# A change to a kernel

A Trainium2 kernel in raw Bass. Each change is traced through the code before it is run; then its result is given, and at the end why.

## The inputs

From the reference program:

~~~python
D_MODEL = 1024
BATCH = 1
SEQ = 128
DEPTH = 4
DEC_BATCH = 1
DEC_SEQ = 512
PAST_LEN = 128
GRID_W = 64
N_MIXERS = 3
N_ATTN_LAYERS = (DEPTH + 2) // 3
N_RWKV_LAYERS = (DEPTH + 1) // 3
N_POOL_LAYERS = DEPTH // 3
MLA_HEADS = 16
Q_LORA_RANK = 384
KV_LORA_RANK = 256
QK_NOPE_DIM = 64
QK_ROPE_DIM = 32
V_HEAD_DIM = 64
ROPE_THETA = 10000.0
Q_BLOCK = 128
RWKV_HEAD = 64
RWKV_HEADS = D_MODEL // RWKV_HEAD
DECAY_LORA = 64
AAA_LORA = 64
GATE_LORA = 128
RWKV_GN_EPS = 64e-5
POOL_WINDOWS = (2, 4, 8, 16)
POOL_GROUP = D_MODEL // len(POOL_WINDOWS)
D_FF = -(-8 * D_MODEL // (3 * 256)) * 256
ALPHA = (2 * DEPTH) ** 0.25
BETA = (8 * DEPTH) ** -0.25
LN_EPS = 1e-5
RMS_EPS = 1e-6
kernel_name = 'hybrid_mla_rwkv7_pool_diffusion_step'
~~~

The reference program's inputs, by name, type and shape:

~~~text
x_prompt: float32 [1, 128, 1024]
x_sample: float32 [1, 512, 1024]
cache_ckv: float32 [1, 2, 128, 256]
cache_kpe: float32 [1, 2, 128, 32]
state_wkv: float32 [1, 1, 2, 16, 64, 64]
c: float32 [1, 1024]
c_ctx: float32 [1024]
ada_w: float32 [4, 1024, 6144]
ada_b: float32 [4, 6144]
ln_g: float32 [4, 2, 1024]
ln_b: float32 [4, 2, 1024]
ffn_wg: float32 [4, 1024, 2816]
ffn_wu: float32 [4, 1024, 2816]
ffn_wd: float32 [4, 2816, 1024]
mla_wq_a: float32 [2, 1024, 384]
mla_q_norm: float32 [2, 384]
mla_wq_b: float32 [2, 384, 1536]
mla_wkv_a: float32 [2, 1024, 288]
mla_kv_norm: float32 [2, 256]
mla_wkv_b: float32 [2, 256, 2048]
mla_wo: float32 [2, 1024, 1024]
rwkv_mu: float32 [1, 6, 1024]
rwkv_wr: float32 [1, 1024, 1024]
rwkv_wk: float32 [1, 1024, 1024]
rwkv_wv: float32 [1, 1024, 1024]
rwkv_w0: float32 [1, 2, 1024]
rwkv_w1: float32 [1, 2, 1024, 64]
rwkv_w2: float32 [1, 2, 64, 1024]
rwkv_a0: float32 [1, 2, 1024]
rwkv_a1: float32 [1, 2, 1024, 64]
rwkv_a2: float32 [1, 2, 64, 1024]
rwkv_g1: float32 [1, 1024, 128]
rwkv_g2: float32 [1, 128, 1024]
rwkv_k_k: float32 [1, 1024]
rwkv_k_a: float32 [1, 1024]
rwkv_r_k: float32 [1, 16, 64]
rwkv_lnx_g: float32 [1, 1024]
rwkv_lnx_b: float32 [1, 1024]
rwkv_wo: float32 [1, 1024, 1024]
pool_w: float32 [1, 4, 256, 256]
pool_scale: float32 [1, 1024]
~~~

## The kernel

This version passes the check below. Parts that the changes do not touch are left out, as marked.

~~~python
from collections import namedtuple
from contextlib import ExitStack
import numpy as np
import concourse.bass as bass
from concourse import mybir
F32 = mybir.dt.float32
F32R = mybir.dt.float32r
U32 = mybir.dt.uint32
ALU = mybir.AluOpType
ACT = mybir.ActivationFunctionType
AX = mybir.AxisListType
P = 128
D = 1024
KD = D // P
TS, TP = 512, 128
T = TS + TP
HT = T // 2
DEPTH = 4
PAST = 128
GRID_W = 64
HEADS = 16
# ... lines 22 to 32 left out
KEYS = PAST + T
OUT_BUFFERS = 4
CH = 8
RAW, RS = 3, 4
MIXER = [i % 3 for i in range(DEPTH)]
ADA_SLOTS, ADA_SPLITS = 4, 3
ADA_UNITS = 24
# ... lines 40 to 47 stand in the diff
USED_BASE = [LATE_STEPS + _n for _n in UNIT_BASE]
RED_BASE = [ADA_LATE + _n // 2 for _n in UNIT_BASE]
_UP = {**{_f: (_f,) for _f in range(10)}, **{_f: (_f + 2,) for _f in range(12, 20)}}
# ... lines 51 to 60 left out
NC = T // CK
# ... lines 62 to 72 left out
C_MLA_IN, C_MLA_V, C_MLA_HEADS, C_OUT = 6, 2, HEADS // 2, KD
C_RWKV_LORA, C_RWKV_UP, C_RWKV_RKV = 3, 5, 24
C_POOL = 2
HEADS_AT = C_MLA_IN + C_MLA_V
HEADS_AHEAD = 2
BLOCKS = 10
C_FFN = (NF * 2 * KD + NF * KD) // CH
C_MIX = [C_MLA_IN + C_MLA_V + C_MLA_HEADS + C_OUT, C_RWKV_LORA + C_RWKV_UP + C_RWKV_RKV + C_OUT, C_POOL]
# ... lines 81 to 83 left out
NCHUNK = LAYER_BASE[-1]
# ... lines 85 to 118 left out
FILLS = (("z0", -2), ("z1", -2), ("A0", 2), ("A1", 2), ("A2", 2), ("bonus", 2), ("norm", 3), ("spread0", 3), ("spread1", 3),
         ("V", 1), ("W", 1), ("X", 1))
OPENING = {-1: (("A0", 2), ("A1", 2), ("A2", 2), ("V", 1), ("W", 1), ("X", 1)),
           0: (("norm", 2), ("bonus", 1), ("spread0", 2), ("spread1", 2),
               ("A0", 2), ("A1", 2), ("A2", 2), ("bonus", 2), ("norm", 3), ("spread0", 3), ("spread1", 3),
               ("V", 1), ("W", 1), ("X", 1))}
FILL = bank_fills()
MLA_IN = (3, 4, 5, 0, 1, 2)
# ... lines 127 to 169 left out
class Weights:
# ... lines 171 to 175 left out
    def leave(self, iters):
        i, per = self.loop
        assert self.tile - self.start == per * CH
        self.tile, self.loop = self.start + per * iters * CH, None
    def next(self, n=1):
        c, k = divmod(self.tile, CH)
# ... lines 182 to 192 left out
def build(nc, a, o):
    ctx = ExitStack()
    with ctx:
# ... lines 196 to 202 left out
        raw = sb("w_raw", [P, RAW, CH * P])
# ... lines 204 to 208 left out
        sc_c = sb("silu_c", [P, KD, 2])
# ... lines 210 to 235 left out
        ada_land = [sem(f"ada_land{i}") for i in range(ADA_SLOTS)]
        unit_land = [sem(f"unit_land{i}") for i in range(2)]
        unit_used, unit_red, unit_sum, late_used = sem("unit_used"), sem("unit_red"), sem("unit_sum"), sem("late_used")
        ada_mm, ada_row, ada_hi, ada_lo = sem("ada_mm"), sem("ada_row"), sem("ada_hi"), sem("ada_lo")
# ... lines 240 to 242 left out
        def scope(fill):
            m = M()
            with ExitStack() as st:
                fill(m, lambda n, s, dt=F32: sb(n, s, dt, st))
            return m
        def f_ada(m, g):
            m.rows = g("ada_rows", [4, 6 * D])
            m.hi, m.lo = ([g(f"ada_{n}{i}", [P, 4, 512], F32R) for i in range(ADA_SPLITS)] for n in ("hi", "lo"))
            m.ring = [g(f"ada_ring{i}", [P, 4, 512]) for i in range(ADA_SLOTS)]
        def f_late(m, g):
            g("late_gap0", [P, 5 * T])
            m.acc = [g("late_acc0", [P, 2, 512])]
            m.product = g("late_product", [P, 512])
# ... lines 256 to 261 stand in the diff
                m.t32 = g(f"f_t32{L}", [P, 2, T])
                m.part, m.owed = m.t32[:, 0, 0:ADA_UNITS // 2 * 32], m.t32[:, 1, 0:OWED // 2 * 32]
                m.sil, m.a32 = g(f"f_sil{L}", [P, 2, T]), g(f"f_a32{L}", [P, 2, T])
                m.ahi, m.alo = g(f"f_ahi{L}", [P, FHALF[0], T], F32R), g(f"f_alo{L}", [P, FHALF[0], T], F32R)
                m.unit = [g(f"f_unit{L}{i}", [P, 4, 512]) for i in range(2)]
                m.acc = g(f"f_acc{L}", [P, 2, 512])
            return f
        def f_ln(t):
            def f(m, g):
                g(f"ln_gap{t}", [P, (KD if t % 2 else 2 * KD) * T])
                m.X, m.S = g(f"ln_X{t}", [P, 3, T]), g(f"ln_S{t}", [P, 5, T])
                m.diag = [m.X[:, n, :] for n in range(2)]
            return f
        def f_mla(L):
            def f(m, g):
# ... lines 277 to 280 left out
                m.khi, m.klo = g(f"m_khi{L}", [P, 2, KEYS], F32R), g(f"m_klo{L}", [P, 2, KEYS], F32R)
                m.K = g(f"m_K{L}", [P, 2, KEYS])
                m.V = g(f"m_V{L}", [P, 6, D])
                with ExitStack() as e:
                    h = lambda n, s, dt=F32: sb(n, s, dt, e)
                    m.q32 = h(f"m_q32{L}", [P, 3, T])
                    m.c32 = h(f"m_c32{L}", [P, 2, KEYS])
# ... lines 288 to 293 left out
                m.O = g(f"m_O{L}", [P, T])
                m.diag = g(f"m_diag{L}", [P, BLOCKS, P])
                m.neg = g(f"m_neg{L}", [P, 2])
# ... lines 297 to 303 stand in the diff
            m.hset = [(g(f"r_hhi{i}", [P, KD, T], F32R), g(f"r_hlo{i}", [P, KD, T], F32R)) for i in range(2)]
            m.t32 = g("r_t32", [P, 2, T])
            m.xx = g("r_xx", [P, KD, T])
            m.o32 = g("r_o32", [P, OUT_BUFFERS, T])
            m.act32 = g("r_act", [P, T])
        def f_rwb(m, g):
# ... lines 310 to 313 left out
            flat = lambda t: t.rearrange("p a t -> p (a t)").rearrange("p (c a t) -> p c a t", c=NC, a=2)
            m.AR, m.BT, m.KT = ([None] * 3 for _ in range(3))
            m.AR[0] = [flat(x[:, 2 * d:2 * d + 2, :]) for d in range(2)]
# ... lines 317 to 366 left out
            m.hp = g("p_hp", [P, 2, T + 64])
            m.b = g("p_b", [P, 2, T + 64])
            m.cnt = g("p_cnt", [P, 4, T])
# ... lines 370 to 376 stand in the diff
        m_rwa, m_rwc, m_pool = scope(f_rwa), scope(f_rwc), scope(f_pool)
        r_d = nc.dram_tensor("r_scratch", (KD, P, T), F32, kind="Internal").ap()
        k_d = nc.dram_tensor("k_scratch", (KD, P, T), F32, kind="Internal").ap()
        v_d = nc.dram_tensor("v_scratch", (NCH, P, D), F32, kind="Internal").ap()
# ... lines 381 to 395 left out
        q_ln = uses("ln", dict(ksum=1, d=2, sh=KD - 2, sq=KD, cp=2, red=4, acc=2, tr=4, rd=1, var=1, sd=1, diag=2, bc=2, cen=KD, nrm=KD), 2 * DEPTH)
# ... lines 397 to 399 left out
        q_mla = dict(zip(m_mla, uses("mla", dict(
            tab=112, in_mm=6, in_ev=5, kr=1, st=2, rot=1, sums=2, v_mm=12, v_ev=12, head_mm=24, q_ev=16, sc=80, nmax=80, pexp=80, tr=80,
            pta=80, ptd=72, av=40, oev=16, diag=80, ohi=16, olo=16, cd=3, rsd=2, hi2=2, kc=1, klo=1, rec=40), len(m_mla))))
# ... lines 403 to 417 left out
        def _(sp):
# ... lines 419 to 424 left out
            def stream(first, last):
                n = first
                while n < last:
                    loops = (last - n) // RAW
                    if n >= RAW and n % RAW == 0 and loops > 1:
                        with sp.Fori(0, loops) as i:
                            for u in range(RAW):
                                chunk(u, n, a["w"][i * RAW + (n + u)], i * RAW + (n + u - RAW + 1))
                        n += loops * RAW
                    else:
                        chunk(n % RAW, n, a["w"][n], n - RAW + 1 if n >= RAW else None)
                        n += 1
            def pieces(first, order, n0=0, n1=None):
                for n, runs in enumerate(order[n0:n1], first + n0):
                    if n >= RAW:
                        sp.wait_ge(w_split, n - RAW + 1)
                    k = 0
                    for c, k0, count in runs:
                        sp.dma_start(raw[:, n % RAW, k * P:(k + count) * P], a["w"][first + c][:, k0 * P:(k0 + count) * P]
                                     ).then_inc(w_part[n % RAW] if k else w_land[n % RAW], 16)
                        k += count
            def heads(L):
# ... lines 447 to 463 left out
                def values(j):
# ... lines 465 to 470 left out
                    for h in range(2):
                        n0 = j * P + 64 * h
                        sp.dma_start(m.v[b][HALF[h], :, :], v_d.rearrange("c (f t) n -> t (c f) n", f=2)[:, :, n0:n0 + CK]).then_inc(q.ldv, 16)
                        sp.dma_start(m.S0[b][HALF[h], :, :], a["s0"][j][HALF[h], :, HALF[h]]).then_inc(q.ldv, 16)
# ... lines 475 to 498 left out
                def inverses_in(j):
# ... lines 500 to 502 left out
                    if j >= 1:
                        sp.wait_ge(q.emptied, FILL["X", j - 1])
# ... lines 505 to 514 left out
                pieces(first, order, len(order) - 2, len(order) - 1)
# ... lines 516 to 521 left out
                sp.dma_start(m.low[0:4 * UNITS, :, :],
                             a["pmask"][0:B, 1, 0:B].unsqueeze(0).to_broadcast([4 * UNITS, B, B])).then_inc(q.const, 16)
                pieces(first, order, len(order) - 1)
                for i in spans():
# ... lines 526 to 550 left out
                    if i == -2:
                        receptances(1)
                        stream(first + len(order), first + len(order) + RAW)
# ... lines 554 to 556 left out
            src = a["ada_w"][0].rearrange("(k p) n -> p k n", p=P)
            for u in range(ADA_FIRST):
                slot = u % ADA_SLOTS
                if u >= ADA_SLOTS:
                    sp.wait_ge(ada_lo, u - ADA_SLOTS + 1)
                sp.dma_start(m_ada.ring[slot][:, :, :],
                             src[:, 4 * (u % 2):4 * (u % 2) + 4, (u // 2) * 512:(u // 2 + 1) * 512]
# ... lines 564 to 576 stand in the diff
                if MIXER[L] == 1:
                    held = LAYER_BASE[L] + C_RWKV_LORA + C_RWKV_UP + C_RWKV_RKV + RAW
                    pieces(LAYER_BASE[L], rwkv_chunks(), 0, -2)
# ... lines 580 to 596 stand in the diff
                    stream(LAYER_BASE[L] + C_MLA_IN, LAYER_BASE[L + 1])
                else:
                    stream(LAYER_BASE[L], LAYER_BASE[L + 1])
        @block.gpsimd
        def _(pool):
            def split(raw_slot, slot, land, used, n1):
# ... lines 603 to 607 left out
                half = CH * P // 2
# ... lines 609 to 613 left out
            def stream(first, last):
                for n in range(first, last):
                    split(n % RAW, n % RS, 16 * (n // RAW + 1), n - RS + 1 if n >= RS else None, n + 1)
            def heads():
# ... lines 618 to 650 left out
                def product(j):
# ... lines 652 to 659 left out
                def centre(j):
                    pool.wait_ge(q.tmu, j + 1)
                    tt(m.ys[:, :, :], m.ys[:, :, :], m.mu[:, :].unsqueeze(2).to_broadcast(CC), ALU.subtract).then_inc(q.cen, 1)
                def normed(j):
                    lx = lambda n: m.lnx[j % 3][:, n:n + 1, :].to_broadcast(CC)
                    pool.wait_ge(q.tvar, j + 1)
                    pool.wait_ge(q.emptied, FILL["bonus", j])
                    tt(m.y2[:, :, :], m.v[j % 3][:, :, :], m.bon[j % 4][:, :].unsqueeze(2).to_broadcast(CC), ALU.mult)
                    pool.wait_ge(q.trc, j + 1)
                    ch(tt(m.ys[:, :, :], m.ys[:, :, :], m.var[:, :].unsqueeze(2).to_broadcast(CC), ALU.mult))
# ... lines 670 to 672 left out
                for i in spans():
                    if 0 <= i + 2 < PAIRS:
                        scaled(i + 2, 0)
                        scaled(i + 2, 1)
                        product(i + 2)
# ... lines 678 to 686 left out
                stream(heads_at, heads_at + 2)
# ... lines 688 to 690 left out
                tt(v[:, :, :], v[:, :, :], m.bon[FINAL % 4][:, :].unsqueeze(2).to_broadcast(CC), ALU.mult).then_inc(q.vb, 1)
            def attention(L):
                m, q = m_mla[L], q_mla[L]
                ch = late_chain
                chunk = LAYER_BASE[L] + HEADS_AT + HEADS_AHEAD
                def lo_part(j):
                    for n, (t0, t1) in enumerate(((0, TS), (TS, T))):
                        pool.wait_ge(q.ohi, q.at.ohi + 2 * j + n + 1)
                        nc.gpsimd.tensor_tensor(m.hlo[:, j, t0:t1], m.O[:, t0:t1], m.hhi[:, j, t0:t1].bitcast(F32), ALU.subtract).then_inc(q.olo, 1)
                def diagonal(j, u):
                    pool.wait_ge(q.rec, q.at.rec + 5 * j + u // 2 + 1)
                    if j:
                        pool.wait_ge(q.av, q.at.av + 5 * j - (1 if u < 8 else 0))
# ... lines 704 to 712 stand in the diff
                    step, acc, product = m_late.step[1][s % 2], m_late.acc[1], m_late.product
# ... lines 714 to 722 stand in the diff
                    last.then_inc(late_used, 1)
                    pool.wait_ge(late_used, s + 1)
                late = L == 0
                for j in range(HEADS // 2):
                    if late and j < LATE_PAIR:
                        late_step(4 * j)
                        late_step(4 * j + 1)
                    if late and j == LATE_PAIR:
                        pool.wait_ge(unit_red, ADA_LATE)
                    if j:
                        lo_part(j - 1)
                    stream(chunk + j, chunk + j + 1)
                    for u in range(BLOCKS):
                        if late and j < LATE_PAIR and u in (2, 4):
                            late_step(4 * j + 1 + u // 2)
# ... lines 738 to 741 left out
            stream(0, HEADS_AT + HEADS_AHEAD)
            attention(0)
            stream(HEADS_AT + HEADS_AHEAD + HEADS // 2, LAYER_BASE[mixed])
            landed, order = [0] * RAW, rwkv_chunks()
            def rwkv_pieces(n0, n1):
                for n, runs in enumerate(order[n0:n1], LAYER_BASE[mixed] + n0):
                    if len(runs) > 1:
                        landed[n % RAW] += 16 * (len(runs) - 1)
                        pool.wait_ge(w_part[n % RAW], landed[n % RAW])
# ... lines 751 to 757 left out
            stream(heads_at + 2, LAYER_BASE[pooled] + RS)
            pool.wait_ge(pooled_tiles.val, pooled_tiles.at.val + KD)
            stream(LAYER_BASE[pooled] + RS, LAYER_BASE[again] + HEADS_AT + HEADS_AHEAD)
            attention(again)
            stream(LAYER_BASE[again] + HEADS_AT + HEADS_AHEAD + HEADS // 2, NCHUNK)
        @block.tensor
        def _(pe):
# ... lines 765 to 782 left out
            def ada():
                m = m_ada
                def turned_rows(cb):
                    pe.wait_ge(ada_row, cb + 1)
                    for n in range(4 * cb, 4 * cb + 4):
                        mm(ps[:, 6, 2 * n:2 * n + 2], m.rows[0:4, n * P:(n + 1) * P], fold, start=True, stop=True)
                for cb in range(ADA_FIRST // 2):
                    if cb >= 2:
                        pe.wait_ge(ada_row, cb - 1)
                    for kh in range(2):
                        unit = 2 * cb + kh
                        pe.wait_ge(ada_lo, unit + 1)
                        hi, lo = m.hi[unit % ADA_SPLITS], m.lo[unit % ADA_SPLITS]
                        for n, r in enumerate((hi, lo)):
                            for k in range(4):
                                last = mm(ps[0:4, 4 + cb % 2, :], sc_hl[:, 4 * kh + k, :], r[:, k, :],
# ... lines 799 to 829 left out
            def selected(sums, n, b=2):
                part = sums.rearrange("p (c d t r) -> p c t d r", c=n, d=2, r=4)
# ... lines 832 to 834 left out
            def unit_sums(L):
                pe.wait_ge(unit_red, RED_BASE[L] + UNITS_OF[L] // 2)
                selected(m_ffn[L].part, ADA_UNITS // 2).then_inc(unit_sum, 1)
# ... lines 838 to 848 left out
            def totals(t, upd, at):
                m, q = m_ln[t], q_ln[t]
                pe.wait_ge(q.sh, q.at.sh + KD - 2)
                pe.wait_ge(q.acc, q.at.acc + 1)
                turned(t, m.S[:, 0, :], 2)
                pe.wait_ge(q.acc, q.at.acc + 2)
# ... lines 855 to 873 left out
            def ffn(L):
                m, q = m_ffn[L], q_ffn[L]
                f0, dn = 0, 0
                for nf in FHALF:
# ... lines 878 to 892 left out
                    for c in range(KD):
                        if c == 1:
                            pe.wait_ge(q.act, q.at.act + f0)
                        if L == 0 and f0 < NF and c == 1:
                            pe.wait_ge(unit_red, ADA_LATE + OWED // 2)
# ... lines 898 to 925 left out
            def mla(L):
# ... lines 927 to 1064 left out
                if L == 0:
                    pe.wait_ge(unit_red, ADA_LATE)
                    selected(m.part[:, :], ADA_LATE, 4).then_inc(unit_sum, 1)
# ... lines 1068 to 1071 left out
            def rwkv(L):
# ... lines 1073 to 1197 left out
                def solve(j, s):
                    g = 10 * j + s
                    if s == 0:
                        pe.wait_ge(q.emptied, FILL["X", j])
# ... lines 1202 to 1253 left out
                def corner(j, name):
                    X, A = m.XF[j % 2], m.stage[j % 2]
# ... lines 1256 to 1425 left out
        def _(act):
# ... lines 1427 to 1429 left out
            def ada():
                m = m_ada
                for u in range(ADA_FIRST + 3):
                    if u < ADA_FIRST:
                        act.wait_ge(ada_land[u % ADA_SLOTS], 16 * (u // ADA_SLOTS + 1))
                        if u >= ADA_SPLITS:
                            act.wait_ge(ada_mm, u - ADA_SPLITS + 1)
                        nc.scalar.copy(m.hi[u % ADA_SPLITS][:, :, :], m.ring[u % ADA_SLOTS][:, :, :]).then_inc(ada_hi, 1)
                    if u >= 4 and u % 2 == 0:
                        cb = u // 2 - 2
                        act.wait_ge(ada_mm, 2 * cb + 2)
                        nc.scalar.copy(m.rows[0:4, cb * 512:(cb + 1) * 512], ps[0:4, 4 + cb % 2, :]).then_inc(ada_row, 1)
# ... lines 1442 to 1444 left out
            def load_unit(L, h):
                if h >= 2:
                    act.wait_ge(unit_used, USED_BASE[L] + h - 1)
                l, c = unit_source(L, h)
                src = a["ada_w"][l].rearrange("(k p) n -> p k n", p=P)
                act.dma_start(m_ffn[L].unit[h % 2][:, :, :], src[:, 4 * (h % 2):4 * (h % 2) + 4, c * 512:(c + 1) * 512]
                              ).then_inc(unit_land[h % 2], 16)
# ... lines 1452 to 1466 left out
            def squares(t, upd, at):
                m, q = m_ln[t], q_ln[t]
                af(warm, eps[:, 3:4], ACT.Sqrt, bias=eps[:, 3:4])
                for c in range(KD):
# ... lines 1471 to 1474 left out
                    if c in (4, 5):
                        nc.scalar.copy(m.X[:, c - 3, :], x[:, c, :]).then_inc(q.cp, 1)
# ... lines 1477 to 1483 left out
            def ffn(L):
# ... lines 1485 to 1490 left out
                split_h(2 * L + 1, x, lambda kt, cd: (hmod[:, 0, kt, cd:cd + 1], hmod[:, 1, kt, cd:cd + 1]),
# ... lines 1492 to 1512 left out
            def mla(L):
                m, q = m_mla[L], q_mla[L]
                jj = L // 3
                if L:
                    split_h(2 * L, x, lambda kt, cd: (hmix[:, 0, kt, cd:cd + 1], hmix[:, 1, kt, cd:cd + 1]), m.t32, m.hhi,
                            q_ln[2 * L - 1])
                else:
                    split_h(2 * L, x, lambda kt, cd: (mods[0][:, KD + kt, cd:cd + 1], mods[0][:, kt, cd:cd + 1]), m.t32, m.hhi)
# ... lines 1521 to 1525 left out
                for kt in range(2):
                    act.wait_ge(q.in_mm, q.at.in_mm + kt + 1)
                    nc.scalar.copy(halves(m.c32[:, kt, PAST:KEYS]), pair(kt)).then_inc(q.in_ev, 1)
                    act.wait_ge(q.in_ev, q.at.in_ev + kt + 1)
                    last = af(m.sq[:, kt, :], m.c32[:, kt, PAST:KEYS], ACT.Square)
# ... lines 1531 to 1540 left out
                act.wait_ge(q.cd, q.at.cd + 2)
                nc.scalar.copy(m.khi[:, :, :], m.c32[:, :, :]).then_inc(q.hi2, 1)
                act.dma_start(o["ckv"][jj], m.c32[:, :, PAST + TS:KEYS]).then_inc(outs_done, 16)
# ... lines 1544 to 1547 left out
                    nc.scalar.copy(halves(m.q32[:, kt, :]), pair(2 * kt - 1)).then_inc(q.in_ev, 1)
                    act.wait_ge(q.in_ev, q.at.in_ev + kt + 3)
                    last = af(m.sq[:, kt, :], m.q32[:, kt, :], ACT.Square)
                last.then_inc(q.st, 1)
                def value(n):
                    act.wait_ge(q.v_mm, q.at.v_mm + n + 1)
                    nc.scalar.copy(m.V[:, n // 2, (n % 2) * 512:(n % 2 + 1) * 512], ps[:, V_BANKS[n % 4], :]).then_inc(q.v_ev, 1)
                value(0)
                value(1)
                act.wait_ge(q.sums, q.at.sums + 2)
                af(halves(m.rs[:, 0, :]), pair(1), ACT.Sqrt, bias=eps[:, 1:2], scale=1.0 / QR).then_inc(q.rsd, 1)
                for n in range(2, 6):
                    value(n)
                act.wait_ge(q.cd, q.at.cd + 3)
# ... lines 1562 to 1566 left out
                def expanded(j):
                    act.wait_ge(q.head_mm, q.at.head_mm + 3 * j + 1)
                    nc.scalar.copy(m.K[64:128, 1, :].rearrange("p (h t) -> p h t", h=2), ps[64:128, 0:2, 0:KEYS // 2]).then_inc(q.pta, 1)
# ... lines 1570 to 1587 left out
                for j in range(HEADS // 2):
                    expanded(j)
                    if L == 0 and j == LATE_PAIR:
                        act.wait_ge(unit_red, ADA_LATE)
# ... lines 1592 to 1603 left out
            def rwkv(L):
# ... lines 1605 to 1609 left out
                for kt in range(KD):
# ... lines 1611 to 1617 left out
                    for cd, (t0, t1) in enumerate(((0, TS), (TS, T))):
                        last = af(x[:, kt, t0:t1], x[:, kt, t0:t1], ACT.Identity,
                                  bias=hmix[:, 1, kt, cd:cd + 1], scale=hmix[:, 0, kt, cd:cd + 1])
# ... lines 1621 to 1928 left out
            def pooling(L):
# ... lines 1930 to 1932 left out
                def padded(kt):
# ... lines 1934 to 1938 left out
                    for cd, (t0, t1, d0) in enumerate(((0, TS, 16), (TS, T, 48))):
                        last = af(m.hp[:, kt % 2, t0 + d0:t1 + d0], x[:, kt, t0:t1], ACT.Identity,
                                  bias=hmix[:, 1, kt, cd:cd + 1], scale=hmix[:, 0, kt, cd:cd + 1])
# ... lines 1942 to 1955 left out
            ch(af(sc_c[:, :, :], cond, ACT.Silu))
            nc.scalar.copy(sc_hi[:, :, :], sc_c[:, :, :]).then_inc(s_init, 1)
# ... lines 1958 to 1968 left out
        def _(dve):
            end = Ends(dve)
            ch = Chain(dve, chain_dve)
            tt, ts, stt, cp = nc.vector.tensor_tensor, nc.vector.tensor_scalar, nc.vector.scalar_tensor_tensor, nc.vector.tensor_copy
            def ada():
                m = m_ada
                for u in range(ADA_FIRST):
                    dve.wait_ge(ada_hi, u + 1)
                    tt(m.lo[u % ADA_SPLITS][:, :, :], m.ring[u % ADA_SLOTS][:, :, :], m.hi[u % ADA_SPLITS][:, :, :].bitcast(F32),
                       ALU.subtract).then_inc(ada_lo, 1)
# ... lines 1979 to 1982 left out
            def shifted(L, n0, n1):
                mod = mods[L % 2]
                ch(tt(mod[:, n0:n1, :], mod[:, n0:n1, :], adab[:, L, n0:n1].unsqueeze(2).to_broadcast([P, n1 - n0, 2]), ALU.add))
                for part in (1, 4):
                    if n0 <= part * KD < n1:
                        s = mod[:, part * KD:(part + 1) * KD, :]
                        ch(ts(s, s, 1.0, None, ALU.add))
            def modulation(L, n0=0, n1=6 * KD):
                mod = mods[L % 2]
                shifted(L, n0, n1)
                both = lambda l, s, n: lnp[:, l, s, n, :].unsqueeze(2).to_broadcast([P, KD, 2])
                ts(lna[:, 0, :, :], lnp[:, L, 0, :, :], ALPHA, None, ALU.mult)
                for n in range(2):
                    last = tt(hmod[:, n, :, :], mod[:, 4 * KD:5 * KD, :], both(L, 0, n), ALU.mult)
                if L:
                    ts(lna[:, 1, :, :], lnp[:, L - 1, 1, :, :], ALPHA, None, ALU.mult)
# ... lines 1999 to 2003 left out
                    last = tt(hmix[:, 1, :, :], hmix[:, 1, :, :], mod[:, 0:KD, :], ALU.add)
                ch(last)
            def unit_step(L, h):
# ... lines 2007 to 2013 stand in the diff
                        by = sc_c[:, 4 * kh + k, cd:cd + 1]
                        if kh == 0 and k == 0:
                            last = ts(acc[:, cd, :], unit[:, k, :], by, None, ALU.mult)
                        else:
                            last = stt(acc[:, cd, :], unit[:, k, :], by, acc[:, cd, :], ALU.mult, ALU.add)
                    if k < 3:
                        ch(last)
                last.then_inc(unit_used, 1)
                dve.wait_ge(unit_used, USED_BASE[L] + h + 1)
                if kh:
                    flat = acc.rearrange("p d n -> p (d n)")
                    out = m.owed[:, 32 * c:32 * c + 32] if h < owed else m.part[:, 32 * c - 16 * owed:32 * c - 16 * owed + 32]
                    nc.vector.tensor_reduce(out, flat.rearrange("p (b x) -> p b x", x=32), AX.X, ALU.add, apply_transpose=True).then_inc(unit_red, 1)
                    dve.wait_ge(unit_red, RED_BASE[L] + c + 1)
# ... lines 2028 to 2032 left out
            def scale_x():
                for kt in range(KD):
                    last = ts(x[:, kt, :], x[:, kt, :], ALPHA, None, ALU.mult)
                ch(last)
            def gated(c, b, gate, done):
                for h, t0, t1, cd in PIECES:
                    xs = x[:, c, h * HT + t0:h * HT + t1]
                    last = stt(xs, ps[:, 2 * b + h, t0:t1], gate[:, c, cd:cd + 1], xs, ALU.mult, ALU.add)
                last.then_inc(done, 1)
            def shift(t, c):
                xs = halves(x[:, c, :])
                return stt(xs, pair(3), -1.0 / P, xs, ALU.mult, ALU.add)
# ... lines 2045 to 2048 left out
            def sums(t, c, upd, at):
                m, q = m_ln[t], q_ln[t]
                add = lambda out, src: nc.vector.tensor_reduce(out, src.rearrange("p c t -> p t c"), AX.X, ALU.add)
# ... lines 2052 to 2056 left out
                elif c == 3:
                    dve.wait_ge(q.d, q.at.d + 2)
                    dve.wait_ge(upd, at + 4)
                    add(m.X[:, 0, :], x[:, 0:4, :]).then_inc(q.red, 1)
# ... lines 2061 to 2063 left out
                elif c == 5:
                    dve.wait_ge(q.red, q.at.red + 2)
                    dve.wait_ge(q.cp, q.at.cp + 2)
                    add(m.S[:, 0, :], m.X[:, :, :]).then_inc(q.red, 1)
                    dve.wait_ge(q.sq, q.at.sq + 6)
                    add(m.S[:, 1, :], m.S[:, 2:5, :]).then_inc(q.red, 1)
                elif c == 6:
                    dve.wait_ge(q.red, q.at.red + 4)
                    dve.wait_ge(upd, at + 7)
                    tt(m.S[:, 0, :], m.S[:, 0, :], x[:, 6, :], ALU.add).then_inc(q.acc, 1)
                    dve.wait_ge(q.sq, q.at.sq + 7)
                    tt(m.S[:, 1, :], m.S[:, 1, :], m.S[:, 2, :], ALU.add).then_inc(q.acc, 1)
            def scales(t):
                m, q = m_ln[t], q_ln[t]
                def total(n, b):
                    dve.wait_ge(q.tr, q.at.tr + n)
                    src = ps[:, 2 * b:2 * b + 2, :].rearrange("p b c -> p (b c)")[:, 0:T].rearrange("p (j t) -> p j t", j=NCH)
                    return nc.vector.tensor_reduce(cols[:, n, :], src, AX.X, ALU.add)
                def diagonal(n, c):
                    tt(m.diag[n].rearrange("p (j t) -> p j t", j=NCH), ident.unsqueeze(1).to_broadcast([P, NCH, P]),
                       cols[:, c, :].unsqueeze(2).to_broadcast([P, NCH, P]), ALU.mult).then_inc(q.diag, 1)
# ... lines 2085 to 2087 left out
                ts(cols[:, 1, :], cols[:, 1, :], -1.0 / D, None, ALU.mult)
                ch(ts(cols[:, 2, :], cols[:, 2, :], 1.0 / D, None, ALU.mult))
# ... lines 2090 to 2094 left out
                stt(cols[:, 5, :], cols[:, 4, :], 1.0 / D, cols[:, 2, :], ALU.mult, ALU.add).then_inc(q.var, 1)
# ... lines 2096 to 2099 left out
            def normalise(t, step, ahead=2):
# ... lines 2101 to 2108 left out
                for k in range(KD):
# ... lines 2110 to 2113 left out
                    step(k)
            def norm_and_split(t, t32, hhi, hlo, affine=True):
# ... lines 2116 to 2127 left out
                for kt in range(KD):
                    last = ts(x[:, kt, :], x[:, kt, :], lna[:, t % 2, 0, kt:kt + 1], lna[:, t % 2, 1, kt:kt + 1], ALU.mult, ALU.add)
# ... lines 2130 to 2182 left out
            def mla(L):
                m, q = m_mla[L], q_mla[L]
                jj = L // 3
                qn = C("qn").rearrange("p (l k) -> p l k", l=2)[:, jj, :]
                kvn = C("kvn").rearrange("p (l k) -> p l k", l=2)[:, jj, :]
                if L:
# ... lines 2189 to 2197 stand in the diff
                    c = m.c32[:, kt, PAST:KEYS]
# ... lines 2199 to 2204 stand in the diff
                for kt in range(3):
                    c = m.q32[:, kt, :]
                    last = stt(c, c, qn[:, kt:kt + 1], m.rs[:, 0, :], ALU.mult, ALU.mult)
                last.then_inc(q.cd, 1)
# ... lines 2209 to 2211 left out
                def expanded(j):
                    dve.wait_ge(q.head_mm, q.at.head_mm + 3 * j + 1)
                    cp(m.K[0:64, 0, :].rearrange("p (h t) -> p h t", h=2), ps[0:64, 0:2, 0:KEYS // 2])
# ... lines 2215 to 2224 left out
                def maximum(j, u):
                    g, b = BLOCKS * j + u, 2 * (u % 2)
                    dve.wait_ge(q.sc, q.at.sc + g + 1)
                    s, over = (ps[:, b:b + 2, 0:HT], AX.XY) if u < 8 else (ps[:, b, 0:P], AX.X)
                    ch(nc.vector.tensor_reduce(m.mx[:, u % 2:u % 2 + 1], s, over, ALU.max))
                    ts(m.neg[:, u % 2:u % 2 + 1], m.mx[:, u % 2:u % 2 + 1], -SM_SCALE, None, ALU.mult).then_inc(q.nmax, 1)
                def turned(j, u):
                    g = 5 * j + u // 2
                    dve.wait_ge(q.tr, q.at.tr + BLOCKS * j + u + 1)
                    if g >= 2:
                        dve.wait_ge(q.av, q.at.av + g - 1)
                    b, n = (4, 512) if u < 8 else (5, P)
# ... lines 2237 to 2243 stand in the diff
                        if k:
                            last = stt(acc[:, cd, :], step[:, :], by, acc[:, cd, :], ALU.mult, ALU.add)
# ... lines 2246 to 2257 stand in the diff
                for j in range(HEADS // 2):
                    expanded(j)
                    queries(j, 0)
# ... lines 2261 to 2266 left out
                    maximum(j, 1)
                    for u in range(8):
                        turned(j, u)
# ... lines 2270 to 2283 stand in the diff
                    dve.wait_ge(unit_sum, 1)
                    ch(cp(mods[0][:, 16:40, :], ps[:, 4, HT:HT + 8 * ADA_LATE].rearrange("p (t c) -> p t c", c=2)))
                    modulation(0, 16, 40)
                out_proj(L, mods[L % 2][:, 2 * KD:3 * KD, :])
            def rwkv(L):
                m, q = m_rwa, q_rwa
                def neighbours(kt):
# ... lines 2291 to 2297 left out
                    ch(stt(xx, xx, 0.5, h, ALU.mult, ALU.subtract))
                ORDER = (0, 1, 4, 5, 2, 3)
                def lo_part(n):
                    idx, kt = divmod(n, KD)
# ... lines 2302 to 2308 left out
                def body(idx, kt):
# ... lines 2310 to 2317 left out
                    stt(m.t32[:, kt % 2, :], m.xx[:, kt, :], mu_c[:, ORDER[idx], kt:kt + 1], x[:, kt, :],
# ... lines 2319 to 2334 left out
                flat = lambda t: t.rearrange("p c t -> p (c t)")
                dve.wait_ge(q_rwa.mm, DOWNS)
                ts(m.cols[:, :], rwp[:, :, 5], -1.0, 1.0, ALU.mult, ALU.add).then_inc(q.ready, 1)
# ... lines 2338 to 2356 left out
                def scan(j):
# ... lines 2358 to 2360 left out
                    for d in range(2):
                        nc.vector.tensor_tensor_scan(flat(m.PS[:, d, :, :]), flat(m.keep[:, :, :]), flat(m.LW[:, d, :, :]), 0.0, ALU.mult, ALU.add).then_inc(q.scan, 1)
                def norms(j):
# ... lines 2364 to 2366 left out
                    cp(m.nkk[:, :].rearrange("p (a n) -> p a n", n=64), m.nrm[:, :].unsqueeze(2).to_broadcast([P, 2 * NCH, 64])).then_inc(q.spr, 1)
# ... lines 2368 to 2381 left out
                def mean(j):
                    dve.wait_ge(q.tsum, j + 1)
                    ch(nc.vector.tensor_reduce(m.mu[:, :], m.ys[:, :, :], AX.X, ALU.add))
                    ts(m.mu[:, :], m.mu[:, :], 1.0 / 64, None, ALU.mult).then_inc(q.tmu, 1)
                def variance(j):
                    dve.wait_ge(q.tsq, j + 1)
                    nc.vector.tensor_reduce(m.var[:, :], m.y2[:, :, :], AX.X, ALU.add).then_inc(q.tvar, 1)
# ... lines 2389 to 2403 left out
                def final_norm(j):
# ... lines 2405 to 2414 left out
                    nc.vector.tensor_reduce(m.var[:, :], y2, AX.X, ALU.add).then_inc(q.tvar, 1)
# ... lines 2416 to 2677 left out
    for L in range(DEPTH):
# ... lines 2679 to 2735 left out
def kernel(**inputs):
# ... lines 2737 to 2742 left out
    stream = np.empty((NCHUNK, P, CH, P), np.float32)
# ... lines 2744 to 2757 left out
    s0 = w["state_wkv"][0, 0].reshape(2, KD, 2, 64, 64)
# ... lines 2759 to 2761 left out
    arrays = dict(
# ... lines 2763 to 2765 left out
        s0=s0b,
# ... lines 2767 to 2785 left out
~~~

## The check

Each version is built for the chip and then run in the instruction-level simulator with its race detector on. The run must end, and the outputs must be finite and agree with the reference within bounds. A version can fail by a data race, a semaphore race, a deadlock, NaN or inf, wrong values, a read of memory that it has not written, or a refusal by the build. The simulator fills memory that was never written with NaN and refuses most reads of bytes that still belong to an earlier tile.

## Change 1, to the kernel above

~~~diff
--- before.py
+++ after.py
@@ -40,8 +40,13 @@
 UNIT = 4 * 512
 ADA_FIRST = 8
 ADA_LATE = 6
-LATE_STEPS = KD * ADA_LATE // 2
+EARLY, EARLY_BUFFERS = 2, 6
+EARLY_STEPS = KD * EARLY
+PAIR_STEPS = (KD, 3 * KD)
+LATE_STEPS = EARLY_STEPS + PAIR_STEPS[0]
 LATE_PAIR = 6
+VECTOR_AT = {(0, 3): 0, (0, 5): 1, (1, 3): 2, (1, 5): 3, (2, 3): 4, (3, 3): 5, (4, 3): 6, (5, 3): 7}
+LATE_TOTAL = {1: 2, 3: 3, 5: 5}
 OWED = 4
 UNITS_OF = [ADA_UNITS + OWED] + [ADA_UNITS] * (DEPTH - 2)
 UNIT_BASE = [sum(UNITS_OF[:_l]) for _l in range(DEPTH - 1)]
@@ -256,6 +261,10 @@
             g("late_gap1", [P, 3 * T - 1536 + 5 * T])
             m.step = [[g(f"late_step{i}{n}", [P, 512]) for n in range(2)] for i in range(2)]
             m.acc.append(g("late_acc1", [P, 2, 512]))
+        def f_early(m, g):
+            g("early_gap", [P, 20 * T + 3 * T + P + 6 * T + 6 * KEYS + 2 * D - 2 * T])
+            m.step = [g(f"early_step{n}", [P, 512]) for n in range(EARLY_BUFFERS)]
+            m.acc = g("early_acc", [P, 2, 512])
         def f_ffn(L):
             def f(m, g):
                 m.hhi, m.hlo = g(f"f_hhi{L}", [P, KD, T], F32R), g(f"f_hlo{L}", [P, KD, T], F32R)
@@ -297,7 +306,9 @@
                 m.total = g(f"m_total{L}", [P, BLOCKS])
                 m.rc = g(f"m_rc{L}", [P, BLOCKS])
                 m.mx = g(f"m_mx{L}", [P, 2])
-                m.part = g(f"m_part{L}", [P, 32 * ADA_LATE]) if L == 0 else None
+                if L == 0:
+                    g("m_tail", [P, 208])
+                    m.part = g("m_part", [P, 32 * ADA_LATE])
             return f
         def f_rwa(m, g):
             m.hid = {k: (g(f"r_{k}hi", [P, T], F32R), g(f"r_{k}lo", [P, T], F32R)) for k in "wag"}
@@ -370,7 +381,7 @@
         m_rwb = scope(f_rwb)
         whi = sb("w_hi", [P, RS, CH * P], F32R)
         wlo = sb("w_lo", [P, RS, CH * P], F32R)
-        m_ada, m_late = scope(f_ada), scope(f_late)
+        m_ada, m_early, m_late = scope(f_ada), scope(f_early), scope(f_late)
         m_ffn = [scope(f_ffn(L)) for L in range(DEPTH)]
         m_ln = [scope(f_ln(t)) for t in range(2 * DEPTH)]
         m_mla = {L: scope(f_mla(L)) for L in range(DEPTH) if MIXER[L] == 0}
@@ -564,13 +575,26 @@
                              ).then_inc(ada_land[slot], 16)
             pieces(0, [[(c, 0, CH)] for c in MLA_IN], 0, 1)
             sp.dma_start(x[:, :, :], a["x"].rearrange("k p t -> p k t")).then_inc(s_x, 16)
+            def early_step(s):
+                c, k = divmod(s, KD)
+                if s == 0:
+                    sp.wait_ge(ada_lo, ADA_FIRST)
+                if s >= EARLY_BUFFERS:
+                    sp.wait_ge(unit_used, s - EARLY_BUFFERS + 1)
+                cb = c + ADA_FIRST // 2
+                sp.dma_start(m_early.step[s % EARLY_BUFFERS][:, :], a["ada_w"][0][k * P:(k + 1) * P, cb * 512:(cb + 1) * 512]
+                             ).then_inc((*ada_land, *unit_land)[s % EARLY_BUFFERS], 16)
             def late_step(s, i):
                 c, k = divmod(s, KD)
                 if s == 0:
                     sp.wait_ge(q_mla[0].in_mm, q_mla[0].at.in_mm + C_MLA_IN)
+                    sp.wait_ge(unit_used, EARLY_STEPS)
                 if s >= 2:
-                    sp.wait_ge((unit_used, late_used)[i], s - 1)
-                cb = 2 * c + i + ADA_FIRST // 2
+                    if i:
+                        sp.wait_ge(late_used, s - 1)
+                    else:
+                        sp.wait_ge(unit_used, EARLY_STEPS + s - 1)
+                cb = (EARLY + 2, EARLY + c + c // 2)[i] + ADA_FIRST // 2
                 sp.dma_start(m_late.step[i][s % 2][:, :], a["ada_w"][0][k * P:(k + 1) * P, cb * 512:(cb + 1) * 512]
                              ).then_inc(ada_land[2 * i + s % 2], 16)
             for L in range(DEPTH):
@@ -580,17 +604,28 @@
                     heads(L)
                     stream(held, LAYER_BASE[L + 1])
                 elif L == 0:
-                    pieces(0, [[(c, 0, CH)] for c in MLA_IN], 1)
+                    pieces(0, [[(c, 0, CH)] for c in MLA_IN], 1, 3)
+                    for s in range(EARLY_BUFFERS):
+                        early_step(s)
+                    pieces(0, [[(c, 0, CH)] for c in MLA_IN], 3)
                     n = HEADS_AT + HEADS_AHEAD + RAW
-                    stream(C_MLA_IN, n)
+                    stream(C_MLA_IN, HEADS_AT + 1)
+                    for i, (s0, s1) in enumerate(((6, 11), (11, 14), (14, EARLY_STEPS), (0, 0))):
+                        for s in range(s0, s1):
+                            early_step(s)
+                        stream(HEADS_AT + 1 + i, HEADS_AT + 2 + i)
                     for s in range(2):
                         late_step(s, 1)
                         late_step(s, 0)
+                    vector = 2
                     for j in range(LATE_PAIR):
                         stream(n + j, n + j + 1)
-                        for s in range(4 * j + 2, min(4 * j + 6, LATE_STEPS)):
+                        for s in range(4 * j + 2, min(4 * j + 6, PAIR_STEPS[1])):
                             late_step(s, 1)
-                            late_step(s, 0)
+                        for s in range(vector, PAIR_STEPS[0]):
+                            if s - 2 in [VECTOR_AT[p] for p in VECTOR_AT if p[0] == j]:
+                                late_step(s, 0)
+                                vector = s + 1
                     stream(n + LATE_PAIR, LAYER_BASE[1])
                 elif MIXER[L] == 0:
                     pieces(LAYER_BASE[L], [[(c, 0, CH)] for c in MLA_IN])
@@ -704,9 +739,9 @@
                     nc.gpsimd.tensor_tensor(m.diag[:, u, :], ident, m.rc[:, u:u + 1].to_broadcast([P, P]), ALU.mult).then_inc(q.diag, 1)
                 def late_step(s):
                     c, k = divmod(s, KD)
-                    pool.wait_ge(ada_land[2 + s % 2], 16 * (ADA_FIRST // ADA_SLOTS + s // 2 + 1))
+                    pool.wait_ge(ada_land[2 + s % 2], 16 * (ADA_FIRST // ADA_SLOTS + 3 + s // 2 + 1))
                     if k == 0 and c:
-                        pool.wait_ge(unit_red, 2 * c)
+                        pool.wait_ge(unit_red, EARLY + c)
                     if s == 0:
                         pool.wait_ge(q.in_mm, q.at.in_mm + C_MLA_IN)
                         pool.wait_ge(q.kr, q.at.kr + 1)
@@ -714,9 +749,9 @@
                     for cd in range(2):
                         by = sc_c[:, k, cd:cd + 1]
                         if k == 0:
-                            last = nc.gpsimd.tensor_scalar(acc[:, cd, :], step[:, :], by, None, ALU.mult)
+                            last = nc.gpsimd.tensor_tensor(acc[:, cd, :], step[:, :], by.to_broadcast([P, 512]), ALU.mult)
                         else:
-                            ch(nc.gpsimd.tensor_scalar(product[:, :], step[:, :], by, None, ALU.mult))
+                            ch(nc.gpsimd.tensor_tensor(product[:, :], step[:, :], by.to_broadcast([P, 512]), ALU.mult))
                             last = nc.gpsimd.tensor_tensor(acc[:, cd, :], acc[:, cd, :], product[:, :], ALU.add)
                             if cd == 0:
                                 ch(last)
@@ -2007,7 +2042,7 @@
                 m = m_ffn[L]
                 c, kh = divmod(h, 2)
                 owed = OWED if L == 0 else 0
-                dve.wait_ge(unit_land[h % 2], 16 * (UNIT_BASE[L] // 2 + h // 2 + 1))
+                dve.wait_ge(unit_land[h % 2], 16 * (2 + UNIT_BASE[L] // 2 + h // 2 + 1))
                 acc, unit = m.acc, m.unit[h % 2]
                 for k in range(4):
                     for cd in range(2):
@@ -2189,9 +2224,37 @@
                     norm_and_split(2 * L - 1, m.t32, m.hhi, m.hlo)
                 else:
                     split_lo(2 * L, m.t32, m.hhi, m.hlo)
+                def late_total(c):
+                    if c < EARLY:
+                        acc = m_early.acc
+                    elif c == EARLY + 2:
+                        acc = m_late.acc[0]
+                    else:
+                        acc = m_late.acc[1]
+                        dve.wait_ge(late_used, KD * (c - EARLY + (c < EARLY + 2)))
+                    flat = acc.rearrange("p d n -> p (d n)").rearrange("p (b x) -> p b x", x=32)
+                    nc.vector.tensor_reduce(m.part[:, 32 * c:32 * c + 32], flat, AX.X, ALU.add, apply_transpose=True).then_inc(unit_red, 1)
+                def early_steps(s0, s1):
+                    for s in range(s0, s1) if L == 0 else ():
+                        c, k = divmod(s, KD)
+                        landed = 16 * (s // EARLY_BUFFERS + 1) + (16 * ADA_FIRST // ADA_SLOTS if s % EARLY_BUFFERS < ADA_SLOTS else 0)
+                        dve.wait_ge((*ada_land, *unit_land)[s % EARLY_BUFFERS], landed)
+                        for cd in range(2):
+                            by, acc = sc_c[:, k, cd:cd + 1], m_early.acc[:, cd, :]
+                            if k:
+                                last = stt(acc, m_early.step[s % EARLY_BUFFERS][:, :], by, acc, ALU.mult, ALU.add)
+                            else:
+                                last = ts(acc, m_early.step[s % EARLY_BUFFERS][:, :], by, None, ALU.mult)
+                        last.then_inc(unit_used, 1)
+                        dve.wait_ge(unit_used, s + 1)
+                        if k == KD - 1:
+                            late_total(c)
+                            dve.wait_ge(unit_red, c + 1)
+                early_steps(0, 8)
                 dve.wait_ge(q.tab, q.at.tab + 16 * 7)
                 dve.wait_ge(q.in_mm, q.at.in_mm + 3)
                 tt(halves(m.kraw[:, :]), pair(2), halves(m.tab[:, 2, :]), ALU.mult).then_inc(q.kr, 1)
+                early_steps(8, 11)
                 dve.wait_ge(q.rsd, q.at.rsd + 1)
                 ch(nc.vector.reciprocal(m.rs[:, 1, :], m.rs[:, 1, :]))
                 for kt in range(2):
@@ -2199,6 +2262,7 @@
                     stt(c, c, kvn[:, kt:kt + 1], m.rs[:, 1, :], ALU.mult, ALU.mult).then_inc(q.cd, 1)
                 dve.wait_ge(q.hi2, q.at.hi2 + 1)
                 tt(m.klo[:, :, :], m.c32[:, :, :], m.khi[:, :, :].bitcast(F32), ALU.subtract).then_inc(q.klo, 1)
+                early_steps(11, EARLY_STEPS)
                 dve.wait_ge(q.rsd, q.at.rsd + 2)
                 dve.wait_ge(q.in_ev, q.at.in_ev + 5)
                 ch(nc.vector.reciprocal(m.rs[:, 0, :], m.rs[:, 0, :]))
@@ -2237,7 +2301,7 @@
                     cp(m.pt[:, g % 2, u % 2, 0:n], ps[:, b, 0:n]).then_inc(q.ptd, 1)
                 def late_step(s):
                     c, k = divmod(s, KD)
-                    dve.wait_ge(ada_land[s % 2], 16 * (ADA_FIRST // ADA_SLOTS + s // 2 + 1))
+                    dve.wait_ge(ada_land[s % 2], 16 * (ADA_FIRST // ADA_SLOTS + 3 + s // 2 + 1))
                     step, acc = m_late.step[0][s % 2], m_late.acc[0]
                     for cd in range(2):
                         by = sc_c[:, k, cd:cd + 1]
@@ -2246,12 +2310,7 @@
                         else:
                             last = ts(acc[:, cd, :], step[:, :], by, None, ALU.mult)
                     last.then_inc(unit_used, 1)
-                    dve.wait_ge(unit_used, s + 1)
-                def late_total(c):
-                    if c % 2:
-                        dve.wait_ge(late_used, KD * (c // 2 + 1))
-                    flat = m_late.acc[c % 2].rearrange("p d n -> p (d n)").rearrange("p (b x) -> p b x", x=32)
-                    nc.vector.tensor_reduce(m.part[:, 32 * c:32 * c + 32], flat, AX.X, ALU.add, apply_transpose=True).then_inc(unit_red, 1)
+                    dve.wait_ge(unit_used, EARLY_STEPS + s + 1)
                 def reciprocals(j, qt):
                     dve.wait_ge(q.pexp, q.at.pexp + BLOCKS * j + 2 * qt + 2)
                     nc.vector.reciprocal(m.rc[:, 2 * qt:2 * qt + 2], m.total[:, 2 * qt:2 * qt + 2]).then_inc(q.rec, 1)
@@ -2270,14 +2329,14 @@
                         maximum(j, u + 2)
                         if u % 2:
                             reciprocals(j, u // 2)
-                        if L == 0 and j < LATE_PAIR:
-                            if u % 2 == 0:
-                                late_step(4 * j + u // 2)
-                            if j % 2 and u >= 6:
-                                late_total(j - 1 + u - 6)
-                                dve.wait_ge(unit_red, j + u - 6)
+                        if L == 0 and (j, u) in VECTOR_AT:
+                            late_step(VECTOR_AT[j, u])
+                            if VECTOR_AT[j, u] == KD - 1:
+                                late_total(EARLY + 2)
                     turned(j, 9)
                     reciprocals(j, 4)
+                    if L == 0 and j in LATE_TOTAL:
+                        late_total(LATE_TOTAL[j])
                 output(HEADS // 2 - 1, 0)
                 output(HEADS // 2 - 1, 1)
                 if L == 0:
~~~

### Trace

1. The diff in order.
   - Constants: 16 early steps, vector/Pool late steps (8, 24), `LATE_STEPS` = 16 + 8 = 24, tables `VECTOR_AT` and `LATE_TOTAL`.
   - `f_early`: a gap, six 512-column buffers and a 1024-column accumulator.
   - `f_mla`: `m_tail` of 208 columns before `m_part`.
   - Scope list: `m_early`.
   - SP: `early_step`, new waits and column blocks in `late_step`, new streaming order.
   - Pool: land threshold, `unit_red` threshold, `tensor_scalar` replaced by a broadcast `tensor_tensor`.
   - Vector: `unit_land` base +2, `early_steps` at three places in `mla`, `late_total` moved, late steps thinned out.

2. Column blocks. Early c = 0, 1 loads cb = 4, 5. Pool c = 0, 1, 2 gives `EARLY + c + c // 2` = 2, 3, 5, so cb = 6, 7, 9. The vector block is `EARLY + 2` = 4, so cb = 8. `late_total` writes slices 0, 1, 2, 3, 4, 5 of `m.part`, each once. `selected(m.part[:, :], ADA_LATE, 4)` therefore sees the same order as before.

3. Land counts. `ada` leaves 8 // 4 = 2 landings, value 32, on each `ada_land`. Early slot s % 6 covers s = 0, 6, 12 on slot 0, and likewise three landings on slots 1 to 3. Slots 4 and 5 receive two each (4, 10 and 5, 11). Vector waits at s = 0 for 16 + 32 = 48, at s = 12 for 48 + 32 = 80, and at s = 10 on `unit_land[0]` for 32. Late thresholds are 16 * (2 + 3 + s // 2 + 1), which is 96 at s = 0. FFN thresholds gain 2. All agree. A buffer's next DMA waits `unit_used` ≥ s - 5, so no two DMAs share a semaphore in flight, which meets the DMA warning in the Trainium skill ("DMA: Bandwidth & Descriptors").

4. `unit_used`: 16 early plus 8 late is 24, equal to the old `LATE_STEPS`, so `USED_BASE` holds. SP late step 0 waits for 16. Late s waits for 16 + s - 1, which is 17 at s = 2 and follows vector step 0. `unit_red`: 1, 2 early, 3 after j = 1, 4 after j = 3, 5 at (5, 3), 6 after j = 5. Pool waits for 2 + c, which is 3 at step 8 and 4 at step 16. `late_used` waits are 8, 16, 24. These close.

5. Could SP and Vector wait on each other? SP issues early 0 to 5 after three pieces, then chunks up to 8. Chunk 8 needs `w_split` 6, so chunk 5 split and, with RS = 4, chunks 0 and 1 used. Printed vector code reaches `early_steps(0, 8)` after `split_lo`, so PE has its operands. Early 6 to 10 need `unit_used` 1 to 5. Early 11 to 13 follow chunk 9, which needs `w_split` 7 and three chunks used. Early 14 and 15 follow chunk 10, which needs chunk 3 used. Query inputs need no vector result after `klo`, as far as printed. In the heads, SP at j = 0 issues Pool steps 2 to 5 and vector steps 2, 3; at j = 1 Pool 6 to 9 and vector 4, 5; at j = 2 vector 6; at j = 3 vector 7; at j = 5 Pool 22, 23. The vector wait for 24 comes after its own work for j = 5, while Pool runs step 23 at u = 4. No cycle appears.

6. Streams: (6, 9), then 9, 10, 11, 12 singly, ending at 13, equal to n = 8 + 2 + 3. No chunk is lost.

7. Pool operands: `by.to_broadcast([P, 512])` is an SBUF [P,1] column with step 0, as in the existing `m.rc` broadcast. Product and accumulator are SBUF, and no PSUM is touched.

8. Where does `m_early` lie? The gap is 20T + 3T + P + 6T + 6·KEYS + 2D - 2T = 27T + P + 4608 + 2048 = 24064 columns. Six buffers plus accumulator are 3072 + 1024 = 4096 = 4D, ending at 28160. In `f_mla`, `m.khi`, `m.klo`, `m.K` total 6·KEYS and are followed directly by `m.V`, [P, 6, D]. The lines in front of `m.khi` are left out. If their sum is 27T + P, the early region is exactly `m.V` rows 2 to 5: buffers 0, 1 in row 2, buffers 2, 3 in row 3, buffers 4, 5 in row 4, accumulator in row 5. The terms 6·KEYS + 2D and the exact fit of 4D support this reading. A prefix of 29T + P would start still earlier, inside row 0.

9. Do the ada tensors overlap? `m_ada` ends at 6144 + 12288 + 8192 = 26624, so the ring overlaps the early region. SP's `sp.wait_ge(ada_lo, ADA_FIRST)` comes after the last vector ring read, which itself waits on `ada_hi`. Closed.

10. Who writes `m.V` while early steps run? Scalar's `value(n)` copies into `m.V[:, n // 2, ...]` after `v_mm`. Values 0, 1 fill row 0 and values 2, 3 row 1. Values 4 and 5 fill row 2, and the loop `for n in range(2, 6)` runs before `act.wait_ge(q.cd, q.at.cd + 3)`. Values 6 to 11 come later and are covered by that wait, since `cd` 3 follows `early_steps(11, EARLY_STEPS)` on Vector.

11. Are values 4, 5 ordered after early steps 12 and 13, which use buffers 12 % 6 = 0 and 13 % 6 = 1? Vector increments `q.klo`, then runs `early_steps(11, EARLY_STEPS)`. V's matmuls consume the compressed cache's hi and lo parts, ready at `klo`. Scalar needs `q.sums` 2 and `v_mm` 5, 6. `sums` 2 concerns query squares, made by Scalar from PE results. Between `klo` and `cd` 3, Vector signals the other engines only by `unit_used` and `unit_red`, and no printed PE or Scalar wait in this interval takes either. PE's `mla` lines are left out, but the diff leaves them unchanged, and the earlier version had no early steps there.

12. Could SP order it indirectly? V weights are chunks 6 and 7, issued before early step 6. Steps 12, 13 are issued after chunk 9, steps 14, 15 after chunk 10. None of these gates V's fifth product. Thus Scalar may write row 2 while the DMA writes, or Vector reads, buffers 0 and 1. The engines are independent processors that meet only through semaphores, as the Trainium skill states in "Trainium Architecture — The Big Picture".

13. `m.part` is now written while the temporaries `q32`, `c32` are live. The 208-column pad presumably moves it past them; those sizes are left out, so this stays open.

14. Forecast: counts, indices and progress close. The main fault is row 2 of `m.V` against early buffers 0 and 1, unordered on the printed lines and dependent on the hidden prefix. A race report would come before any wrong value.

Verdict before the run: it fails with a data race (chance of passing: 38 in 100).

### Result

The version failed with a data race.

~~~text
RaceCondition: Single-core race (core 0)
WRITE(m_V0) without proper synchronization with prior op READ(early_step0) which is DVE instruction #58, but this WRITE is only synchronized with DVE instructions through #54.
Prior Instruction I-35230 : DVE TensorScalarPtr out=[dt.float32@early_acc_set+512:[[1024, 128], [1, 512]]] in=[dt.float32@early_step0_set:[[512, 128], [1, 512]], dt.float32@silu_c_set+9:[[16, 128], [1, 1]], dt.float32@early_acc_set+512:[[1024, 128], [1, 512]]] op0=AluOpType.mult reverse0=False op1=AluOpType.add reverse1=False apply_transpose=False is_tensor_scalar_addr=False is_scalar_tensor_tensor=True is_tensor_tensor_scan=False negate_second_output=False  update:S[unit_used]++1
Current Instruction I-31242 : ACT TensorCopy wait:S[mla_v_mm]>=5 out=[dt.float32@m_V0_set+2048:[[6144, 128], [1, 512]]] in=[dt.float32@ps_set:[[4096, 128], [1, 512]]]  update:S[mla_v_ev]++1
~~~

## Trying a fix

Step 11 found it: `m_V0` at +2048 is row 2, so `value(4)`, behind `mla_v_mm` 5. `silu_c` +9 is k = 4, cd = 1, and with `early_step0` that is early step 12. Scalar lacks that use's `unit_used` 13; `value(5)` likewise lacks 14.

~~~diff
--- before.py
+++ after.py
@@ -1593,4 +1593,6 @@
                 af(halves(m.rs[:, 0, :]), pair(1), ACT.Sqrt, bias=eps[:, 1:2], scale=1.0 / QR).then_inc(q.rsd, 1)
                 for n in range(2, 6):
+                    if L == 0 and n >= 4:
+                        act.wait_ge(unit_used, 2 * EARLY_BUFFERS + n - 3)
                     value(n)
                 act.wait_ge(q.cd, q.at.cd + 3)
~~~

The waits are for 13 and 14, the counts of steps 12 and 13, the last users of buffers 0 and 1; later rows stay behind `cd` 3. Vector waits on each count before raising the next, so no increment races. Steps 12 and 13 need chunk 9, not a later value copy, so no cycle shows. The place of `m_part` against the query temporaries rests on left-out sizes and could be a second fault. Chance of passing: 77 in 100.

The patched version passed the check.

The run confirms that waits for 13 and 14 close the race in the simulator; the patched version was not run on a chip. The patch cures the fault and adds no more order than the two buffers' last uses need. It gives up only the freedom to copy values 4 and 5 before those steps. The doubt over `m_part` brought no failure. The printed lines show no other place to mend.

## Why change 1 failed

A scratch buffer's last reader must be ordered before the next writer of its bytes. The rule comes from the code and the message. Before the change no early buffers lay on `m.V`, so `v_mm` sufficed for these copies. The Trainium skill ("Trainium Architecture — The Big Picture") calls unsynchronised access to the same memory a real hazard, so a chip is exposed: Scalar could spoil a step, or a later DMA could overwrite V.

The trace in hindsight. The forecast was right, and by the true cause. Steps 8, 10, 11 and 12 decided it, and they hold.

Step 8 rested on a left-out prefix; the message's overlap of `early_step0` with column 2048 settles that they meet. Step 11 rested on left-out PE lines; the message confirms the missing order for `value(4)`. The pair of early step 13 and `value(5)` is likely, not named. Trace step 13 is wrong to call the sizes of `q32` and `c32` left out: they are printed as `[P, 3, T]` and `[P, 2, KEYS]`. What is not printed is lines 288 to 293, between them and `m.O`, so the place of `m.part` still cannot be computed. The doubt is settled for the simulator only, since the patched version keeps that layout.

To carry over. When scratch buffers are laid over a tensor that another engine fills later in the same phase, compute which rows each buffer covers, and for every writer of those rows find a wait that follows the last use of that buffer, not merely an earlier use.
